# A change to a kernel

A Trainium2 kernel in raw Bass. Each change is traced through the code before it is run; then its result is given, and at the end why.

## The inputs

From the reference program:

~~~python
D_MODEL = 1024
BATCH = 1
SEQ = 512
DEPTH = 1
CHUNK = 64
MEM_LEN = 256
MIX_DIM = D_MODEL
GLA_HEADS = 4
GLA_DV = MIX_DIM // 2 // GLA_HEADS
GLA_DK = GLA_DV // 2
GLA_GATE_RANK = 16
GLA_TAU = 16.0
SB_HEADS = 8
SB_HD = MIX_DIM // 2 // SB_HEADS
SB_BLOCK = 128
MEM_HEADS = 4
MEM_HD = D_MODEL // MEM_HEADS
N_EXPERTS = 32
TOP_K = 4
D_EXPERT = D_MODEL
SWIGLU_LIMIT = 7.0
SWIGLU_ALPHA = 1.702
EXPERT_BLOCK = 128
EPS = 1e-5
Q_G = GLA_HEADS * GLA_DK
V_G = GLA_HEADS * GLA_DV
SB_W = SB_HEADS * SB_HD
IN_SPLITS = (Q_G, Q_G, V_G, GLA_GATE_RANK, V_G, SB_W, SB_W, SB_W)
IN_DIM = sum(IN_SPLITS)
IN_OFFSETS = tuple(int(v) for v in np.cumsum(IN_SPLITS)[:-1])
kernel_name = "hybrid_gla_stickbreak_moe_block"
_drawn_inputs = setup_inputs
def setup_inputs(seed: int = 0) -> dict:
    key = jax.random.key(seed)
    ks = jax.random.split(key, 24)
    def nrm(k, shape, scale):
        return jax.random.normal(k, shape, jnp.float32) * scale
    def gain(k, shape):
        return 1.0 + 0.05 * jax.random.normal(k, shape, jnp.float32)
    L = DEPTH
    return {
        'x': nrm(ks[0], (BATCH, SEQ, D_MODEL), 1.0),
        'mem': nrm(ks[1], (BATCH, MEM_LEN, D_MODEL), 1.0),
        'g_mix': gain(ks[2], (L, D_MODEL)),
        'w_in': nrm(ks[3], (L, D_MODEL, IN_DIM), D_MODEL ** -0.5),
        'w_gla_gate': nrm(ks[4], (L, GLA_GATE_RANK, Q_G), GLA_GATE_RANK ** -0.5),
        'b_gla_gate': nrm(ks[5], (L, Q_G), 0.5),
        'g_gla_head': gain(ks[6], (L, GLA_DV)),
        'w_out': nrm(ks[7], (L, MIX_DIM, D_MODEL), MIX_DIM ** -0.5),
        'g_mem_q': gain(ks[8], (L, D_MODEL)),
        'g_mem_kv': gain(ks[9], (L, D_MODEL)),
        'w_mq': nrm(ks[10], (L, D_MODEL, MEM_HEADS * MEM_HD), D_MODEL ** -0.5),
        'w_mk': nrm(ks[11], (L, D_MODEL, MEM_HEADS * MEM_HD), D_MODEL ** -0.5),
        'w_mv': nrm(ks[12], (L, D_MODEL, MEM_HEADS * MEM_HD), D_MODEL ** -0.5),
        'w_mo': nrm(ks[13], (L, MEM_HEADS * MEM_HD, D_MODEL), (MEM_HEADS * MEM_HD) ** -0.5),
        'g_ffn': gain(ks[14], (L, D_MODEL)),
        'w_router': nrm(ks[15], (L, D_MODEL, N_EXPERTS), D_MODEL ** -0.5),
        'b_router': nrm(ks[16], (L, N_EXPERTS), 0.01),
        'w_gu': nrm(ks[17], (L, N_EXPERTS, D_MODEL, 2 * D_EXPERT), D_MODEL ** -0.5),
        'b_gu': nrm(ks[18], (L, N_EXPERTS, 2 * D_EXPERT), 0.02),
        'w_down': nrm(ks[19], (L, N_EXPERTS, D_EXPERT, D_MODEL), D_EXPERT ** -0.5),
        'b_down': nrm(ks[20], (L, N_EXPERTS, D_MODEL), 0.02),
        'g_final': gain(ks[21], (D_MODEL,)),
    }
def setup_inputs(seed=0):
    import zlib
    import numpy as np
    out = dict(_drawn_inputs(seed))
    spreads = {}
    factors = {'b_gu': 5.846, 'b_down': 6.682}
    for name, (base, spread) in spreads.items():
        noise = np.random.default_rng([zlib.crc32(name.encode()), seed]).standard_normal(out[name].shape)
        drawn = base * np.exp(spread * noise) if base else spread * noise
        out[name] = __import__('jax').numpy.asarray(drawn.astype(out[name].dtype))
    for name, factor in factors.items():
        out[name] = (out[name] * factor).astype(out[name].dtype)
    return out
~~~

## The kernel

This version passes the check below. Parts that the changes do not touch are left out, as marked.

~~~python
from contextlib import ExitStack
import numpy as np
import concourse.bass as bass
from concourse import mybir
F32 = mybir.dt.float32
F32R = mybir.dt.float32r
I32 = mybir.dt.int32
U32 = mybir.dt.uint32
ALU = mybir.AluOpType
ACT = mybir.ActivationFunctionType
AX = mybir.AxisListType
P = 128
T = 512
TT = T // P
D = 1024
KT = D // P
# ... lines 17 to 27 left out
CS = 64
CX = 32
CP = CS + CX
STATIC = 2
BIG = 16
BASE_PAIRS = (E - STATIC) // 2
# ... lines 34 to 36 left out
MAX_PAIRS = (MAX_ITEMS - STATIC) // 2
# ... lines 38 to 44 left out
        self.names, self.bank, self.taker, self.before = [], {}, {}, {}
        self.last, self.next = {}, 0
# ... lines 47 to 49 left out
        self.before[name] = self.last.get(b)
        self.last[b] = name
# ... lines 52 to 76 left out
FINAL = [(0, 0, D), (1, 0, D), (2, 0, D), (3, 0, 512), (3, 512, D)]
def plan_banks():
# ... lines 79 to 105 left out
        for half in range(2):
# ... lines 107 to 118 left out
    for step in ROUTE:
        for part in step[3:] + (step[:3],):
# ... lines 121 to 123 left out
            elif part[0] != "tb":
# ... lines 125 to 131 left out
def build(nc, x, mem, g_mix, w_in, w_gla_gate, b_gla_gate, g_gla_head, w_out, g_mem_q, g_mem_kv,
          w_mq, w_mk, w_mv, w_mo, g_ffn, w_router, b_router, w_gu, b_gu, w_down, b_down, g_final, out):
    plan = plan_banks()
    rows_dram = nc.dram_tensor("rows_scratch", [T, D], F32).ap()
    acc_dram = nc.dram_tensor("acc_scratch", [T + PADS, D], F32).ap()
    with ExitStack() as ctx:
        def sb(name, shape, dt=F32):
            return ctx.enter_context(nc.sbuf_tensor(name, shape, dt))
        def sem(name):
            return ctx.enter_context(nc.semaphore(name))
# ... lines 142 to 145 left out
        X = sb("X", [P, TT, D])
# ... lines 147 to 167 left out
        before = sb("before", [P, P])
# ... lines 169 to 199 left out
        mem_junk = STb[:, 0:D]
# ... lines 201 to 276 left out
        xs = [fl[:, KT * CP * n:KT * CP * (n + 1)].rearrange("p (k c) -> p k c", k=KT) for n in range(2)]
        over_rhs = fl[:, 2 * KT * CP:2 * KT * CP + 16 * 3 * MORE].rearrange("p (n c) -> p n c", n=16)
# ... lines 279 to 283 left out
        no_sums = VGb[:, 0:D]
        sums_at_end = [gu_half for s in (4, 5) for gu_half in (ring[:, s, 0:D], ring[:, s, 2 * D:3 * D])]
# ... lines 286 to 302 left out
        psum = ctx.enter_context(nc.psum_tensor("psum", [P, 8, 512], F32))
        def bank(name):
            return psum[:, plan.bank[name], :]
# ... lines 306 to 341 left out
        s_gzln = sem("gate_log_ready")
        s_loga = sem("log_decay_ready")
        s_kd = sem("decayed_keys_ready")
        s_rgexp = sem("silu_exp_ready")
        s_rgd = sem("silu_gate_ready")
        s_ogr = sem("gla_rstd_ready")
        s_og = sem("gla_rows_ready")
        s_memn = sem("mem_rows_normed")
        s_smax = sem("score_max_ready")
        s_prob = sem("probs_normalized")
        s_rowsout = sem("rows_stored")
        s_accinit = sem("extra_sums_zeroed")
        s_zero = sem("zero_rows_built")
        s_turned = sem("gates_turned")
        s_tout = sem("turned_gates_copied")
        s_x2b = sem("residual_with_bias_ready")
        s_negv = sem("top_value_negated")
        s_gexp = sem("gate_exp_ready")
        s_picks = sem("picks_ready")
        s_gatee = sem("gates_by_expert_ready")
        s_upto = sem("pick_counts_summed")
        s_onehot = sem("tile_pick_onehots_ready")
        s_wrt = sem("router_gain_applied")
        s_r3 = sem("ffn_rstd_ready")
        s_first = sem("first_items_ready")
        s_over = sem("overflow_onehots_ready")
        s_overt = sem("overflow_table_filled")
        s_items = sem("items_ready")
        s_overdone = sem("overflow_rows_in_table")
        s_gidx = sem("gather_index_ready")
        s_xrow = sem("item_rows_gathered")
        s_xt = sem("item_rows_transposed")
        s_m = [sem(f"item_chunk_loaded_{j}") for j in range(8)]
        s_gused = sem("gate_lin_chunk_multiplied")
        s_dused = sem("down_chunk_multiplied")
        s_xs = sem("item_xT_ready")
        s_srow = sem("item_gate_lin_rows_ready")
        s_sgt = sem("item_gate_rows_transposed")
        s_slt = sem("item_lin_rows_transposed")
        s_sgmin = sem("item_gate_clamped")
        s_ltt = sem("item_lin_transposes_taken")
        s_ssig = sem("item_gate_sigmoid_ready")
        s_sact = sem("item_act_ready")
        s_yhi = sem("item_y_hi_ready")
        s_ylo = sem("item_y_lo_ready")
        s_oh = sem("item_slot_tokens_ready")
        s_yrow = sem("extra_y_rows_ready")
        s_rsc = sem("token_tile_spread")
        s_radd = sem("token_tile_added")
        s_sidx = sem("scatter_index_ready")
        s_scat = sem("extra_rows_added")
        s_mstep = sem("item_dve_step")
        s_toki = sem("token_numbers_built")
        s_lastp = sem("last_item_rows_spread")
        s_xfin = sem("last_item_rows_added")
        s_fss = sem("final_square_sum_ready")
        s_fout = sem("final_rows_ready")
        s_out = sem("output_stored")
        class Chain:
            def __init__(self, engine, semaphore):
                self.engine, self.sem, self.n = engine, semaphore, 0
            def inc(self, ins):
                self.n += 1
                ins.then_inc(self.sem, 1)
# ... lines 406 to 458 left out
        def gu_w(c):
            return ring[:, GU_SLOT[c], :].rearrange("p (k c) -> p k c", k=2)
# ... lines 461 to 464 left out
        def last_down_w(c):
            return gu_w(c)[:, :, D:2 * D]
        def gu_rows(e, c):
            return w_gu[0, e, 256 * c:256 * c + 256, :].rearrange("(k p) c -> p k c", p=P)
        def down_rows(e, c):
            return w_down[0, e, 256 * c:256 * c + 256, :].rearrange("(k p) c -> p k c", p=P)
        block = ctx.enter_context(nc.Block())
        @block.sync
        def _(sp):
            for i in range(TT):
                sp.dma_start(X[:, i, :], x[0, i * P:(i + 1) * P, :]).then_inc(s_x[i], 16)
            for n, (s, src, after) in enumerate(LOADS):
                if n == X_AGAIN:
                    for i in range(TT):
                        wait_filled(sp, ("rg", 3))
                        sp.dma_start(X[:, i, :], x[0, i * P:(i + 1) * P, :]).then_inc(s_x[i], 16)
                if after is not None:
                    wait_filled(sp, after)
                if n == 0:
                    sp.dma_start(slot(s)[:, 0:4, :], src[:, 0:4, :]).then_inc(s_qhalf, 16)
                    sp.dma_start(slot(s)[:, 4:8, :], src[:, 4:8, :]).then_inc(s_w[s], 16)
                    sp.dma_start(w_glr[:, :, :], cols(w_in, GLR, 16)).then_inc(s_small, 16)
                    sp.dma_start(w_gate[0:16, :], w_gla_gate[0, :, :]).then_inc(s_small, 16)
                    sp.dma_start(w_gate[16:32, :], w_gla_gate[0, :, :]).then_inc(s_small, 16)
                    sp.dma_start(w_gate[32:33, :], b_gla_gate[0:1, :]).then_inc(s_small, 16)
                    continue
                sp.dma_start(slot(s), src).then_inc(s_w[s], 16)
                if n == 2:
# ... lines 493 to 500 stand in the diff
            for i in range(TT):
# ... lines 502 to 508 stand in the diff
            for c in range(2):
                wait_filled(sp, SLOT_FREED[c // 2])
                load_down(0, c)
            sp.wait_ge(s_xrow, 16)
            wait_filled(sp, SLOT_FREED[1])
            for c in range(2, 4):
# ... lines 515 to 531 stand in the diff
                    load_down(e, c)
            with sp.Fori(1, pairs + 1) as i:
                load_item_gu(2 * i, item(2 * i))
                load_item_down(2 * i - 1, item(2 * i - 1))
                load_item_gu(2 * i + 1, item(2 * i + 1))
                load_item_down(2 * i, item(2 * i))
            d = item(2 * pairs + 1)
            for c in range(4):
                if c == 2:
# ... lines 541 to 547 stand in the diff
                sp.dma_start(out[0, i * P:(i + 1) * P, a:b], xn[:, i, a:b]).then_inc(s_out, 16)
            sp.wait_ge(s_out, 16 * len(FINAL))
        @block.tensor
        def _(pe):
            mm = nc.tensor.matmul
            def begin(name):
                b = plan.before[name]
                if b is not None:
                    wait_emptied(pe, b)
                return bank(name)
            def done(last):
                last.then_inc(s_full, 1)
            def contract_split(dst, lhs, rhs, order=range(KT), before_k=lambda n, k: None, last=True):
                for n, k in enumerate(order):
                    before_k(n, k)
                    for j, (a, b) in enumerate(((0, 0), (0, 1), (1, 0))):
                        ins = mm(dst, lhsT=lhs(a, k), rhs=rhs(b, k), start=n == 0 and j == 0,
                                 stop=n == KT - 1 and j == 2)
                return ins
            def wait_split(name):
                pe.wait_ge(s_chi, split_count(name, 1))
                pe.wait_ge(s_clo, split_count(name, 1))
            pe.wait_ge(s_const, 1)
            pe.wait_ge(s_gain, 64)
            b = begin(("gcols",))
            done(nc.tensor.transpose(b[:, 0:4 * KT], gain_rows, ident[0:4 * KT, 0:4 * KT]))
            def transpose_rows(stage, src, count, tiles_first):
                def transpose(k, i):
                    return nc.tensor.transpose(bank((stage, k))[:, i * P:(i + 1) * P],
                                               src[:, i, k * P:(k + 1) * P], ident[:, :])
# ... lines 578 to 598 left out
            def q_term(j, k, lo_w, lo_x):
                return mm(bank(("qs", j)), lhsT=chunk_part("q", lo_w)[:, k, j * P:(j + 1) * P],
# ... lines 601 to 641 left out
            def fill(g):
# ... lines 643 to 647 left out
                elif kind == "kg":
                    done(contract_split(b[:, 0:256], rows(g[1]), chunk_cols("qg", 256, 256)))
                elif kind in ("vg", "rg"):
                    wait_split(kind)
                    done(contract_split(b, rows(g[1]), chunk_cols(kind, 0, 512)))
                elif kind == "glrT":
                    pe.wait_ge(s_alo, 1)
                    for k in range(KT):
                        for lo in range(2):
                            last = mm(b[0:32, :], lhsT=w_glr_r[:, k, :], rhs=all_rows(lo, k),
                                      start=k == 0 and lo == 0, stop=k == KT - 1 and lo == 1)
                    done(last)
                elif kind == "gz":
                    wait_emptied(pe, ("glrT",))
                    for u in range(2):
                        i = 2 * g[1] + u
                        last = mm(b[:, u * 256:(u + 1) * 256], lhsT=glrT[0:33, i * P:(i + 1) * P],
                                  rhs=w_gate[0:33, :], start=True, stop=True)
                    done(last)
                elif kind == "gs":
                    pe.wait_ge(s_loga, 1)
                    for u in range(2):
                        i = 2 * g[1] + u
                        last = mm(b[:, u * 256:(u + 1) * 256], lhsT=chunk_after[:, :], rhs=log_a[:, i, :],
                                  start=True, stop=True)
                    done(last)
                elif kind == "gend":
                    for j in range(2):
                        for i in range(TT):
                            last = mm(b[:, j * 8 + 2 * i:j * 8 + 2 * i + 2],
# ... lines 678 to 680 left out
                elif kind == "U":
# ... lines 682 to 685 left out
                    for ci, c in enumerate((4 * (u // 2) + u % 2, 4 * (u // 2) + u % 2 + 2)):
                        r = (c % 2) * 64
                        for h in range(4):
                            o = ci * 256 + (h // 2) * P
                            last = mm(b[(h % 2) * 64:(h % 2) * 64 + 64, o:o + P],
# ... lines 691 to 693 left out
                elif kind == "O":
# ... lines 695 to 697 left out
                    for u in range(2):
                        for half in range(2):
                            c = 2 * (2 * tp + u) + half
                            for hh in range(2):
                                o = (u * 2 + hh) * P
                                last = mm(b[half * 64:half * 64 + 64, o:o + P],
# ... lines 704 to 707 left out
                elif kind == "gT":
# ... lines 709 to 712 left out
            def sb_seg(h, i, skip=0):
                bk, col, _ = SB_SEG[i]
                n = T - (i + skip) * P
                return psum[:, 3 * (h % 2) + bk, col + skip * P:col + skip * P + n]
            def sb_scores(p):
                for i in range(TT):
                    for u in range(2):
                        r = 64 * u
                        last = mm(sb_seg(u, i), lhsT=ksT[r:r + 64, p, i * P:(i + 1) * P],
# ... lines 722 to 724 left out
            def sb_suffix(h):
                pe.wait_ge(s_sblo, h + 1)
                for part in (sb_hi[h % 2], sb_lo[h % 2]):
                    for i in range(TT):
                        for i2 in range(i, TT):
                            o = SB_SEG[i2][2]
                            last = mm(sb_seg(h, i, i2 - i), lhsT=(neg_tri_r if i2 == i else neg_ones_r)[:, :],
# ... lines 732 to 734 left out
            def sb_out(p):
                b = begin(("av", p))
                pe.wait_ge(s_sbam, 2 * p + 2)
                for i in range(TT):
                    o = SB_SEG[i][2]
                    for u in range(2):
                        r, c = 64 * u, (2 * p + u) * 64
                        last = mm(b[r:r + 64, i * P:T], lhsT=vs[:, i, c:c + 64],
# ... lines 743 to 765 left out
            def out_part(i, f, first, last):
                for j, (a, b) in enumerate(((0, 0), (0, 1), (1, 0))):
                    ins = mm(bank(("y1", i, 0)), lhsT=(MIX_lo if a else H_hi)[:, f, i * P:(i + 1) * P],
# ... lines 769 to 838 left out
            for hp in range(2):
                for i in range(TT):
                    b = begin(("sc", i, hp))
                    for u in range(2):
                        h = 2 * hp + u
                        for dt in range(2):
                            last = mm(b[:, u * 256:(u + 1) * 256], lhsT=qmT[:, 2 * h + dt, i * P:(i + 1) * P],
# ... lines 846 to 849 left out
            for stage, h in ATTEND:
# ... lines 851 to 858 left out
                else:
                    for mt in range(MT_):
                        wait_emptied(pe, ("pT", h, mt))
                    for dt in range(2):
                        b = begin(("oc", h, dt))
                        for mt in range(MT_):
                            o = h * 256 + dt * P
                            last = mm(b, lhsT=vm[:, mt, o:o + P], rhs=probsT[:, h, mt, :],
                                      start=mt == 0, stop=mt == 1)
                        done(last)
            def keep_clock(n):
                for _ in range(n):
                    mm(psum[:, 2, 0:P], lhsT=ones[:, :], rhs=ident[:, :], start=True, stop=True)
# ... lines 872 to 879 left out
            def route_logits(i):
# ... lines 881 to 883 left out
                for u in range(2):
                    wait_emptied(pe, ("h3", i, u))
                    for k in range(4 * u, 4 * u + 4):
                        last = mm(b[:, 0:E], lhsT=h3T[i % 2][:, k, :], rhs=w_rt[:, k, :], start=k == 0,
                                  stop=k == KT - 1)
                done(last)
            def route_ranks(i):
                b = begin(("rk", i))
                if i > 0:
                    pe.wait_ge(s_upto, i)
                    mm(b[:, 0:E], lhsT=ones[:, :], rhs=picks_upto[:, i - 1, :], start=True, stop=False)
# ... lines 895 to 898 left out
                done(mm(b[:, 0:E], lhsT=before[:, :], rhs=picks[:, i, :], start=i == 0, stop=True))
            def route_table(i):
# ... lines 901 to 904 left out
                for k in range(K):
                    last = mm(b[0:C, 0:2 * E], lhsT=in_slot[i][:, k, :], rhs=pick_rhs[:, K * i + k, 0:2 * E],
# ... lines 907 to 909 left out
            def route_gates():
                b = begin(("tgate",))
                for i in range(TT):
# ... lines 913 to 915 left out
                    for k in range(K):
                        last = mm(b[0:C, 0:E], lhsT=in_slot[i][:, k, :], rhs=pick_rhs[:, K * i + k, 2 * E:3 * E],
                                  start=i == 0 and k == 0, stop=i == TT - 1 and k == K - 1)
                done(last)
            def route(step):
# ... lines 921 to 929 left out
                elif step[0] == "h3":
                    route_transpose(i)
                elif step[0] == "lg":
                    route_logits(i)
                elif step[0] == "rk":
# ... lines 935 to 941 left out
            done(mm(b[:, 0:E], lhsT=ones[:, :], rhs=picks_upto[:, TT - 1, :], start=True, stop=True))
            route_gates()
            def turn_gates():
                for i in range(TT):
                    last = mm(psum[P - E:P, R[1], i * P:(i + 1) * P], lhsT=gate_e[:, i, :], rhs=ident[:, :],
                              start=True, stop=True)
                last.then_inc(s_turned, 1)
            SET = ((3, 4, 5), (0, 1, 2))
            Y = 5
            R = (6, 7)
            LAST_BANKS = ((0, 1), (3, 4), (6, 7), (5, 2))
            LAST_Y = 2
            def x_transpose(t, b, big):
                n = C if big else CS
                per = 4 if big else KT
                for k in range(KT):
                    last = nc.tensor.transpose(psum[:, SET[b][k // per], (k % per) * n:(k % per + 1) * n],
                                               x_rows[0:n, k * P:(k + 1) * P], ident[0:n, 0:n])
                last.then_inc(s_xt, 1)
            def no_wait():
                pass
            def spread_half(i, half, bank, stop=True):
                for term, y in enumerate((y_hi, y_lo)):
                    last = mm(psum[:, bank, :], lhsT=slot_tok[:, half, i * P:(i + 1) * P], rhs=y[:, half, :],
                              start=term == 0, stop=stop and term == 1)
                return last
            def spread_tile(i, stop=True):
                for half in range(2):
                    last = spread_half(i, half, R[half], stop)
                return last
            def spread_bias(i):
                for half in range(2):
                    last = mm(psum[:, R[half], :], lhsT=bias_gates[:, i * P:(i + 1) * P],
                              rhs=bias_rhs[:, half * 512:half * 512 + 512], start=False, stop=True)
                return last
            def spread(i, bias):
                last = spread_tile(i, stop=not bias)
# ... lines 979 to 1002 stand in the diff
                for c in range(4):
                    def before_last():
                        if not spreads:
                            return
                        if c == 0 and big:
                            pe.wait_ge(s_yrow, extras)
                        if c == 1:
                            pe.wait_ge(s_oh, t - 1)
                            pe.wait_ge(s_ylo, t - 1)
                            if bias:
                                pe.wait_ge(s_bd, 16)
                                pe.wait_ge(s_tout, 1)
                        if c >= 1:
                            pe.wait_ge(s_radd, 2 * t - 6 + c)
                    if c == 3:
                        if not isinstance(t, int) or t > 0:
# ... lines 1019 to 1034 stand in the diff
                pe.wait_ge(s_srow, t + 1)
                for u in range(2):
                    for p in range(4):
                        o = u * 512 + p * P
                        last = nc.tensor.transpose(psum[:, SET[b][u], p * P:(p + 1) * P], gl_rows[b][:, o:o + P],
                                                   ident[:, :])
                    if u == 0 and big:
                        for p in range(4):
                            o = 1024 + p * P
                            last = nc.tensor.transpose(psum[:, SET[b][2], p * P:(p + 1) * P], gl_rows[b][:, o:o + P],
                                                       ident[:, :])
                    last.then_inc((s_sgt, s_slt)[u], 1)
            def down_main(b, c, w, to=Y, before_half=no_wait):
                act_m = gate_t[b][:, 0:512].rearrange("p (b h c) -> p b h c", b=4, h=2)
                for k2 in range(2):
                    f = 2 * c + k2
                    if k2 == 1:
                        before_half()
                    for half in range(2):
                        h = (half if b == 0 else 1 - half) * CS
                        last = mm(psum[h:h + CS, to, :], lhsT=act_m[:, f % 4, f // 4, :],
                                  rhs=w[:, k2, half * 512:half * 512 + 512], start=f == 0, stop=f == KT - 1)
                return last
            def down_extra(b, c, to):
                act_x = gate_t[b][:, 512:768].rearrange("p (b h c) -> p b h c", b=4, h=2)
                for k2 in range(2):
                    f = 2 * c + k2
                    for q in range(4):
                        last = mm(psum[CX * q:CX * q + CX, to, 0:256], lhsT=act_x[:, f % 4, f // 4, :],
                                  rhs=down_w(c)[:, k2, q * 256:q * 256 + 256], start=f == 0, stop=f == KT - 1)
                return last
            def down(t, b, big, extra_to=SET[1][2], spreads=False):
# ... lines 1067 to 1069 left out
                for c in range(4):
                    pe.wait_ge(s_m[c], 16 * t + 16)
                    before_half = tile_free if c == 0 else no_wait
                    if not big:
                        last = down_main(b, c, down_w(c), Y, before_half)
                    elif c % 2 == 0:
# ... lines 1076 to 1093 left out
            for n in range(16):
                h = n % 2 * CS
                last = mm(psum[h:h + CS, SET[0][1], 0:3 * MORE], lhsT=over_slot[:, n, 0:CS], rhs=over_rhs[:, n, :],
# ... lines 1097 to 1103 left out
            pairs = pe.value_load(pairs_less_1_i[0:1, 0:1], min_val=BASE_PAIRS - 1, max_val=MAX_PAIRS - 1) + 1
# ... lines 1105 to 1111 left out
                pe.wait_ge(s_ylo, t - 1)
                down(t - 1, 1, True)
                rows_transpose(t, 0, False)
                gate_lin(t + 1, 1, True, spreads=True, extras=i + 1)
                x_transpose(t + 2, 0, False)
                pe.wait_ge(s_ylo, t)
                down(t, 0, False, spreads=True)
                rows_transpose(t + 1, 1, True)
            with pe.Fori(1, pairs) as i:
                pair(i)
            t = small(pairs)
            x_transpose(t + 1, 1, False)
            pe.wait_ge(s_ylo, t - 1)
            pe.wait_ge(s_radd, 2 * t - 3)
            down(t - 1, 1, True)
            turn_gates()
            rows_transpose(t, 0, False)
            gate_lin(t + 1, 1, False, more=False, spreads=True, bias=True)
            pe.wait_ge(s_ylo, t)
            def tile_free():
                pe.wait_ge(s_radd, 2 * t)
            for c in range(4):
                if c == 2:
                    rows_transpose(t + 1, 1, False)
                pe.wait_ge(s_m[c], 16 * t + 16)
                down_main(0, c, down_w(c), Y, tile_free if c == 0 else no_wait).then_inc(s_dused, 1)
                if c == 0:
                    spread(3, True)
            pe.wait_ge(s_sact, t + 2)
# ... lines 1141 to 1147 stand in the diff
                mm(psum[:, 0, 0:P], lhsT=ones[:, :], rhs=ident[:, :], start=True, stop=True)
            for n, (i, half) in enumerate(LAST_ORDER):
                if n == 0:
                    pe.wait_ge(s_ylo, t + 2)
                if n == 2:
                    pe.wait_ge(s_ylo, t + 3)
                spread_half(i, half, LAST_BANKS[i][half]).then_inc(s_lastp, 1)
        @block.scalar
        def _(act):
            ch = Chain(act, s_act)
            go = nc.scalar.activation
            nc.scalar.preload_act_table_set("natural_log_exp_and_others")
            for n, g in enumerate((g_mix, g_mem_q, g_mem_kv, g_ffn)):
                act.dma_start(gain_rows[n * KT:(n + 1) * KT, :],
                              g[0, :].rearrange("(k p) -> k p", p=P)).then_inc(s_gain, 16)
            def took(name, ins):
                assert plan.taker[name] == "act"
                ch_took[0] += 1
                assert plan.emptied(name) == ch_took[0], name
                ins.then_inc(s_act_took, 1)
            ch_took = [0]
            def power_half(dst, src, n):
                ch.link(go(dst, src, ACT.Ln, bias=eps_col[:, :], scale=1.0 / n))
                return go(dst, dst, ACT.Exp, scale=-0.5)
            def norm_rows(base, col):
                for i in range(TT):
                    base(i)
                    ch.link(go(xn[:, i, :], X[:, i, :], ACT.Square, accum_out=ssq[:, col + i:col + i + 1]))
                    ch.link(power_half(rstd[:, col + i:col + i + 1], ssq[:, col + i:col + i + 1], D))
# ... lines 1177 to 1179 left out
            for i in range(TT):
                act.wait_ge(s_x[i], 16)
                ch.link(go(xn[:, i, :], X[:, i, :], ACT.Square, accum_out=ssq[:, i:i + 1]))
                power_half(rstd[:, i:i + 1], ssq[:, i:i + 1], D).then_inc(s_r0, 1)
# ... lines 1184 to 1224 left out
            def fill(g):
# ... lines 1226 to 1230 left out
                elif kind == "vg":
                    took(g, go(vg[:, g[1], :], b, ACT.Copy))
                elif kind == "gs":
                    took(g, go(kd[:, 2 * g[1]:2 * g[1] + 2, :].rearrange("p i c -> p (i c)"), b, ACT.Exp))
                elif kind == "gend":
# ... lines 1236 to 1261 left out
            def sb_log(h):
# ... lines 1263 to 1265 left out
                ch.inc(go(w[:, 0:512], psum[:, b0, :], ACT.Abs))
                ch.link(go(w[:, 512:SB_COLS].rearrange("p (a b) -> p a b", a=2),
                           psum[:, b0 + 1:b0 + 3, 0:384], ACT.Abs))
# ... lines 1269 to 1273 left out
            def sb_exp(h):
# ... lines 1275 to 1277 left out
                ch.inc(go(w[:, 0:512], psum[:, b0, :], ACT.Exp))
                go(w[:, 512:SB_COLS].rearrange("p (a b) -> p a b", a=2), psum[:, b0 + 1:b0 + 3, 0:384],
# ... lines 1280 to 1327 left out
            ch.link(power_half(rstd[:, 12:14], ssq[:, 12:14], D))
# ... lines 1329 to 1391 left out
            def rstd_3(i):
                act.wait_ge(s_res, TT + i + 1)
                ch.link(go(xn[:, i, :], X[:, i, :], ACT.Square, accum_out=ssq[:, 8 + i:9 + i]))
                power_half(rstd[:, 8 + i:9 + i], ssq[:, 8 + i:9 + i], D).then_inc(s_r3, 1)
            def rows_3(i):
                act.wait_ge(s_r3, i + 1)
                go(xn[:, i, :], X[:, i, :], ACT.Copy, scale=rstd[:, 8 + i:9 + i]).then_inc(s_xn, 1)
            def h3_out(i, u=1):
                wait_filled(act, ("h3", i, u))
                if i >= 2:
                    wait_filled(act, ("lg", i - 2))
                took(("h3", i, u), go(h3T[i % 2][:, 4 * u:4 * u + 4, :].rearrange("p k t -> p (k t)"),
                                      bank(("h3", i, u)), ACT.Copy))
            def gate_exp(i):
                act.wait_ge(s_negv, i + 1)
                go(gate4[:, i, :], top_v[:, i, 0:K], ACT.Exp, bias=neg_v0[:, i:i + 1],
                   accum_out=gsum[:, i:i + 1]).then_inc(s_gexp, 1)
            rstd_3(0)
            h3_out(0)
            rows_3(0)
            rstd_3(1)
            gate_exp(0)
            h3_out(1)
            rows_3(1)
            rstd_3(2)
            gate_exp(1)
            h3_out(2)
            rows_3(2)
            rstd_3(3)
            h3_out(3, 0)
            h3_out(3)
            rows_3(3)
            gate_exp(2)
            gate_exp(3)
# ... lines 1426 to 1432 stand in the diff
                ins.then_inc(s_srow, 1)
            def sigmoid(t, b, big):
                act.wait_ge(s_sgmin, t + 1)
                n = KT * (CP if big else CS)
                go(sig_t[b][:, 0:n], gate_t[b][:, 0:n], ACT.Sigmoid, scale=ALPHA).then_inc(s_ssig, 1)
            def y_high(t, b, to=5):
                act.wait_ge(s_dused, 4 * t + 4)
                for h in range(2):
                    at = slice(h * CS, h * CS + CS)
                    ins = go(y_hi[at, h if b == 0 else 1 - h, :], psum[at, to, :], ACT.Copy, scale=gate_col[b][at, :])
                ins.then_inc(s_yhi, 1)
            act.wait_ge(s_rowsout, 16 * TT)
            rows_copy(0, 0, True)
            sigmoid(0, 0, True)
            rows_copy(1, 1, True)
            y_high(0, 0)
            sigmoid(1, 1, True)
            act.wait_ge(s_items, 1)
            pairs = act.value_load(pairs_less_1_i[0:1, 0:1], min_val=BASE_PAIRS - 1, max_val=MAX_PAIRS - 1) + 1
            with act.Fori(1, pairs) as i:
                rows_copy(2 * i, 0, False)
                y_high(2 * i - 1, 1)
                sigmoid(2 * i, 0, False)
                rows_copy(2 * i + 1, 1, True)
                y_high(2 * i, 0)
                sigmoid(2 * i + 1, 1, True)
            rows_copy(2 * pairs, 0, False)
            y_high(2 * pairs - 1, 1)
            sigmoid(2 * pairs, 0, False)
            rows_copy(2 * pairs + 1, 1, False)
            sigmoid(2 * pairs + 1, 1, False)
            y_high(2 * pairs, 0)
            act.wait_ge(s_dused, 8 * pairs + 8)
            for half in range(2):
                at = slice((1 - half) * CS, (2 - half) * CS)
                go(y_hi[at, half, :], psum[at, 2, :], ACT.Copy, scale=gate_col[1][at, :]).then_inc(s_yhi, 1)
            nc.scalar.preload_act_table_set("natural_log_exp_and_others")
            for i in range(TT):
                act.wait_ge(s_xfin, (3, 4, 6, 8)[i])
                ch.link(go(xn[:, i, :], X[:, i, :], ACT.Square, accum_out=ssq[:, i:i + 1]))
                power_half(rstd[:, i:i + 1], ssq[:, i:i + 1], D).then_inc(s_fss, 1)
        @block.vector
        def _(dve):
# ... lines 1476 to 1531 left out
            def sb_softplus(h):
# ... lines 1533 to 1535 left out
                ch.inc(v.scalar_tensor_tensor(s_[:, 0:512], psum[:, b0, :], 0.0, w[:, 0:512],
                                              ALU.max, ALU.add))
                v.scalar_tensor_tensor(s_[:, 512:SB_COLS].rearrange("p (a b) -> p a b", a=2),
                                       psum[:, b0 + 1:b0 + 3, 0:384], 0.0,
# ... lines 1540 to 1564 left out
            def fill(g):
# ... lines 1566 to 1571 left out
                elif kind == "glrT":
                    took(g, v.tensor_copy(glrT[0:32, :], b[0:32, :]))
                elif kind == "qg":
                    took(g, v.tensor_scalar(qg[:, g[1], :], b, 0.125, None, ALU.mult))
                elif kind == "vg":
                    took(g, v.tensor_copy(vg[:, g[1], :], b))
                elif kind == "rg":
                    took(g, v.tensor_copy(rg[:, g[1], :], b))
                elif kind == "O":
# ... lines 1581 to 1587 left out
                elif kind == "kg":
                    took(g, v.tensor_copy(kg[:, g[1], :], b[:, 0:256]))
                elif kind == "gz":
# ... lines 1591 to 1597 left out
                elif kind == "U":
                    u = g[1]
                    prev = ("U", u - 1)
                    for step in range(4):
# ... lines 1602 to 1618 left out
                        elif step == 3:
# ... lines 1620 to 1941 left out
                ch.inc(v.tensor_tensor(over_rhs[:, :, 2 * MORE:3 * MORE], in_more,
                                       gate4.rearrange("p i k -> p (i k)").unsqueeze(2)
                                       .broadcast_to([P, 16, MORE]), ALU.mult))
                v.tensor_tensor(over_slot, iota_c.unsqueeze(1).broadcast_to([P, 16, C]),
                                pick_slot.unsqueeze(2).broadcast_to([P, 16, C]), ALU.is_equal)\
                    .then_inc(s_over, 1)
            def overflow_out():
                dve.wait_ge(s_overt, 1)
                ch.link(v.tensor_copy(over_table[0:CS, :], psum[CS:P, 4, 0:3 * MORE]))
                ch.link(v.tensor_tensor(over_table[0:CS, :], over_table[0:CS, :], psum[0:CS, 4, 0:3 * MORE], ALU.add))
                b = over_table
                dst = rows_out(b, E, MORE)
                ch.inc(v.tensor_copy(extra_row[:, dst], acc_f[CS:C, dst]))
                tokens_out(dst)
                ch.link(gates_of(b[:, 2 * MORE:3 * MORE], dst))
                dve.sem_inc(s_overdone, 1)
            STEPS = 5
            dve.sem_inc(s_radd, 1)
            class Steps:
                def __init__(self, t):
                    self.t, self.n = t, 0
                def link(self, ins):
                    self.n += 1
                    ins.then_inc(s_mstep, 1)
                    dve.wait_ge(s_mstep, STEPS * self.t + self.n)
                def finish(self):
                    assert self.n == STEPS
            BANK = (3, 0)
# ... lines 1970 to 1976 stand in the diff
                        ins = v.tensor_tensor(xs[b][:, 4 * u:4 * u + 4, 0:C],
                                              psum[:, BANK[b] + u, 0:4 * C].rearrange("p (k c) -> p k c", k=4),
                                              gains[:, 4 * u:4 * u + 4, :].broadcast_to([P, 4, C]), ALU.mult)
                else:
                    ins = v.tensor_tensor(xs[b][:, :, 0:CS], psum[:, BANK[b], :].rearrange("p (k c) -> p k c", k=KT),
                                          gains.broadcast_to([P, KT, CS]), ALU.mult)
                ins.then_inc(s_xs, 1)
            def expert(t):
                return dve.value_load(item_expert[0:1, bass.ds(t, 1)], min_val=0, max_val=E - 1)
            def column(t):
                return dve.value_load(item_col[0:1, bass.ds(t, 1)], min_val=0, max_val=COLS - 1)
            def columns(st, t, b, e, col):
                st.link(v.tensor_copy(bias_col[b], bguT[:, :, bass.ds(e, 1)].rearrange("p f o -> p (f o)")))
                st.link(v.tensor_copy(col_row[b], tab[:, bass.ds(col, 1), :].rearrange("p o q -> p (o q)")))
            def add_bias(b, u, to, big):
                bias = bias_col[b][:, 8 * u:8 * u + 8].rearrange("p (h b) -> p b h", h=2).unsqueeze(3)
                ins = v.tensor_tensor(to[:, 0:512].rearrange("p (b h c) -> p b h c", b=4, h=2),
                                      psum[:, BANK[b] + u, :].rearrange("p (b h c) -> p b h c", b=4, h=2),
                                      bias.broadcast_to([P, 4, 2, CS]), ALU.add)
                if big:
                    turned = psum[:, BANK[b] + 2, :].rearrange("p (b u h c) -> p u b h c", b=4, u=2, h=2)
                    for half in range(2):
                        ins = v.tensor_tensor(to[:, 512:768].rearrange("p (b h c) -> p h b c", b=4, h=2)[:, half, :, :],
                                              turned[:, u, :, half, :],
                                              bias[:, :, half, :].broadcast_to([P, 4, CX]), ALU.add)
                return ins
            def activate(st, t, b, big):
                n = KT * (CP if big else CS)
# ... lines 2005 to 2023 left out
            def y_out(t, b, big, bank=5, extra=2):
                if big:
# ... lines 2026 to 2028 left out
                    elif t > 0:
                        dve.wait_ge(s_scat, 16 * t)
                    for q in range(4):
                        ins = v.tensor_scalar(y_extra[:, q * 256:q * 256 + 256], psum[CX * q:CX * q + C - CS, extra, 0:256],
# ... lines 2033 to 2035 left out
                for h in range(2):
                    at = slice(h * CS, h * CS + CS)
                    half = h if b == 0 else 1 - h
                    ins = v.scalar_tensor_tensor(y_lo[at, half, :], psum[at, bank, :], gate_col[b][at, :],
                                                 y_hi[at, half, :].bitcast(F32), ALU.mult, ALU.subtract)
                ins.then_inc(s_ylo, 1)
            def add_tile(t, i):
                dve.wait_ge(s_rsc, 2 * t + i + 1)
                v.tensor_tensor(X[:, i, :], X[:, i, :], psum[:, 6:8, :].rearrange("p a b -> p (a b)"), ALU.add)\
# ... lines 2045 to 2048 left out
            for b in range(2):
                ch.inc(v.memset(xs[b][:, :, C:CP], 0.0))
# ... lines 2051 to 2064 left out
            pairs = dve.value_load(pairs_less_1_i[0:1, 0:1], min_val=BASE_PAIRS - 1, max_val=MAX_PAIRS - 1) + 1
# ... lines 2066 to 2096 left out
            with dve.Fori(1, pairs) as i:
                pair(i)
            xT_out(2 * pairs + 1, 1, False)
            dve.wait_ge(s_turned, 1)
            v.tensor_copy(gates_T, psum[P - E:P, 7, :]).then_inc(s_tout, 1)
            t = small(pairs)
# ... lines 2103 to 2115 left out
            for half in range(2):
                dve.wait_ge(s_yhi, t + 2 + half)
                at = slice((1 - half) * CS, (2 - half) * CS)
                v.scalar_tensor_tensor(y_lo[at, half, :], psum[at, 2, :], gate_col[1][at, :],
                                       y_hi[at, half, :].bitcast(F32), ALU.mult, ALU.subtract).then_inc(s_ylo, 1)
            dve.wait_ge(s_radd, 2 * t + 5)
            def add_last(n):
# ... lines 2123 to 2126 left out
                v.tensor_tensor(X[:, i, o:o + 512], X[:, i, o:o + 512], psum[:, bank, :], ALU.add).then_inc(s_xfin, 1)
# ... lines 2128 to 2141 left out
        def _(pool):
# ... lines 2143 to 2243 left out
            pairs = pool.value_load(pairs_less_1_i[0:1, 0:1], min_val=BASE_PAIRS - 1, max_val=MAX_PAIRS - 1) + 1
            with pool.Fori(2, pairs) as i:
# ... lines 2246 to 2248 left out
            rows_in(2 * pairs + 1, column(2 * pairs + 1), CS)
            rows_add(pairs, column(2 * pairs - 1))
            pool.wait_ge(s_scat, 16 * pairs + 16)
# ... lines 2252 to 2254 left out
def kernel(**inputs):
# ... lines 2256 to 2263 left out
    args.append(nc.dram_tensor("out", (1, T, D), F32, kind="ExternalOutput").ap())
# ... lines 2265 to 2267 left out
~~~

## The check

Each version is built for the chip and then run in the instruction-level simulator with its race detector on. The run must end, and the outputs must be finite and agree with the reference within bounds. A version can fail by a data race, a semaphore race, a deadlock, NaN or inf, wrong values, a read of memory that it has not written, or a refusal by the build. The simulator fills memory that was never written with NaN and refuses most reads of bytes that still belong to an earlier tile. The race detector takes semaphore waits and drains, with what follows from them, as order. Queue order serves between TensorE's matmuls and transposes, except in the row-tile case below; on another engine it does not order a compute instruction's write after an earlier compute instruction's read, whatever the distance. It also counts as data races, when nothing orders them, two engines on one PSUM bank and 32-partition quadrant, reads included; two matmuls from different row tiles of one tiling mode into one bank and quadrant; and two Pool instructions in which different Q7 cores both read or both write the same 16 partitions, the cores being counted from each operand's start partition. A wait on an engine's compute instruction covers its earlier compute instructions. Most reads of SBUF or PSUM bytes last written under another tensor's name are refused, padding included.

## Change 1, to the kernel above

~~~diff
--- before.py
+++ after.py
@@ -493,8 +493,8 @@
                     sp.dma_start(gcols[:, 4 * KT:4 * KT + 1],
                                  g_gla_head[0, :].rearrange("(p a) -> p a", a=1)).then_inc(s_ghead, 16)
                     sp.dma_start(bgu_rows, b_gu[0, :, :]).then_inc(s_bgu, 16)
-            def load_gu(e, c):
-                sp.dma_start(gu_w(c), gu_rows(e, c)).then_inc(s_m[4 + c], 16)
+            def load_gu(e, c, k2):
+                sp.dma_start(gu_w(c)[:, k2, :], gu_rows(e, c)[:, k2, :]).then_inc(s_m[4 + c], 16)
             def load_down(e, c):
                 sp.dma_start(down_w(c), down_rows(e, c)).then_inc(s_m[c], 16)
             sp.wait_ge(s_zero, 1)
@@ -502,7 +502,8 @@
                 sp.dma_start(acc_dram[i * P:(i + 1) * P, :], no_sums).then_inc(s_accinit, 16)
             for c in range(4):
                 wait_filled(sp, SLOT_FREED[GU_SLOT[c]])
-                load_gu(0, c)
+                load_gu(0, c, 0)
+                load_gu(0, c, 1)
             for i in range(TT):
                 sp.wait_ge(s_xn, 2 * TT + i + 1)
                 sp.dma_start(rows_dram[i * P:(i + 1) * P, :], xn[:, i, :]).then_inc(s_rowsout, 16)
@@ -515,17 +516,17 @@
                 load_down(0, c)
             sp.dma_start(bias_rows, b_down[0]).then_inc(s_bd, 16)
             sp.dma_start(g_fin, g_final.rearrange("(a d) -> a d", a=1).broadcast_to([P, D])).then_inc(s_gfin, 16)
-            for c in range(4):
-                sp.wait_ge(s_gused, c + 1)
-                load_gu(1, c)
+            for k in range(KT):
+                sp.wait_ge(s_gused, k + 1)
+                load_gu(1, k // 2, k % 2)
             sp.wait_ge(s_items, 1)
             pairs = sp.value_load(pairs_less_1_i[0:1, 0:1], min_val=BASE_PAIRS - 1, max_val=MAX_PAIRS - 1) + 1
             def item(t):
                 return sp.value_load(item_expert[0:1, bass.ds(t, 1)], min_val=0, max_val=E - 1)
             def load_item_gu(t, e):
-                for c in range(4):
-                    sp.wait_ge(s_gused, 4 * t - 4 + c + 1)
-                    load_gu(e, c)
+                for k in range(KT):
+                    sp.wait_ge(s_gused, KT * t - KT + k + 1)
+                    load_gu(e, k // 2, k % 2)
             def load_item_down(t, e):
                 for c in range(4):
                     sp.wait_ge(s_dused, 4 * t - 4 + c + 1)
@@ -541,7 +542,7 @@
                     sp.wait_ge(s_scat, 16 * pairs + 16)
                     for i in range(TT):
                         sp.dma_start(sums_at_end[i], acc_dram[i * P:(i + 1) * P, :]).then_inc(s_x[i], 16)
-                sp.wait_ge(s_gused, 8 * pairs + 4 + c + 1)
+                sp.wait_ge(s_gused, 2 * KT * pairs + KT + 2 * c + 2)
                 sp.dma_start(last_down_w(c), down_rows(d, c)).then_inc(s_m[4 + c], 16)
             for n, (i, a, b) in enumerate(FINAL):
                 sp.wait_ge(s_fout, n + 1)
@@ -979,24 +980,20 @@
                 if bias:
                     last = spread_bias(i)
                 last.then_inc(s_rsc, 1)
-            def gate_lin_main(b, c, before_last=no_wait):
-                for k2 in range(2):
-                    k = 2 * c + k2
-                    for u in range(2):
-                        if (k2, u) == (1, 1):
-                            before_last()
-                        for half in range(2):
-                            h = half * CS
-                            a = u * D + half * 512
-                            last = mm(psum[h:h + CS, SET[b][u], :], lhsT=xs[b][:, k, 0:CS], rhs=gu_w(c)[:, k2, a:a + 512],
-                                      start=k == 0, stop=k == KT - 1)
+            def gate_lin_main(b, k, before_last=no_wait):
+                for u in range(2):
+                    if u == 1:
+                        before_last()
+                    for half in range(2):
+                        h = half * CS
+                        a = u * D + half * 512
+                        last = mm(psum[h:h + CS, SET[b][u], :], lhsT=xs[b][:, k, 0:CS], rhs=gu_w(k // 2)[:, k % 2, a:a + 512],
+                                  start=k == 0, stop=k == KT - 1)
                 return last
-            def gate_lin_extra(b, c):
-                for k2 in range(2):
-                    k = 2 * c + k2
-                    for q in range(4):
-                        last = mm(psum[CX * q:CX * q + CX, SET[b][2], :], lhsT=xs[b][:, k, CS:CP],
-                                  rhs=gu_w(c)[:, k2, q * 512:q * 512 + 512], start=k == 0, stop=k == KT - 1)
+            def gate_lin_extra(b, k):
+                for q in range(4):
+                    last = mm(psum[CX * q:CX * q + CX, SET[b][2], :], lhsT=xs[b][:, k, CS:CP],
+                              rhs=gu_w(k // 2)[:, k % 2, q * 512:q * 512 + 512], start=k == 0, stop=k == KT - 1)
                 return last
             def gate_lin(t, b, big, more=True, spreads=False, bias=False, extras=None):
                 pe.wait_ge(s_xs, t + 1)
@@ -1019,16 +1016,24 @@
                             pe.wait_ge(s_sact, t)
                         if more:
                             pe.wait_ge(s_xrow, 16 * t + 32)
-                    pe.wait_ge(s_m[4 + c], 16 * t + 16)
+                    k = 2 * c
+                    pe.wait_ge(s_m[4 + c], 32 * t + 16)
                     if not big:
-                        last = gate_lin_main(b, c, before_last)
-                    elif c % 2 == 0:
-                        gate_lin_main(b, c, before_last)
-                        last = gate_lin_extra(b, c)
+                        gate_lin_main(b, k).then_inc(s_gused, 1)
+                        pe.wait_ge(s_m[4 + c], 32 * t + 32)
+                        gate_lin_main(b, k + 1, before_last).then_inc(s_gused, 1)
+                    elif c == 0:
+                        gate_lin_main(b, k)
+                        pe.wait_ge(s_m[4 + c], 32 * t + 32)
+                        gate_lin_main(b, k + 1, before_last)
+                        gate_lin_extra(b, k).then_inc(s_gused, 1)
+                        gate_lin_extra(b, k + 1).then_inc(s_gused, 1)
                     else:
-                        gate_lin_extra(b, c)
-                        last = gate_lin_main(b, c, before_last)
-                    last.then_inc(s_gused, 1)
+                        gate_lin_extra(b, k)
+                        gate_lin_main(b, k).then_inc(s_gused, 1)
+                        pe.wait_ge(s_m[4 + c], 32 * t + 32)
+                        gate_lin_main(b, k + 1, before_last)
+                        gate_lin_extra(b, k + 1).then_inc(s_gused, 1)
                     if spreads and c >= 1:
                         spread(c - 1, bias)
             def rows_transpose(t, b, big):
@@ -1141,7 +1146,7 @@
             def tiles_free():
                 pe.wait_ge(s_radd, 2 * t + 1)
             for c in range(4):
-                pe.wait_ge(s_m[4 + c], 16 * t + 48)
+                pe.wait_ge(s_m[4 + c], 32 * t + 80)
                 down_main(1, c, last_down_w(c), LAST_Y, tiles_free if c == 0 else no_wait).then_inc(s_dused, 1)
             pe.wait_ge(s_oh, t + 2)
             for _ in range(8):
@@ -1426,7 +1431,7 @@
             nc.scalar.preload_act_table_set("sigmoid_and_others")
             BANK = (3, 0)
             def rows_copy(t, b, big):
-                act.wait_ge(s_gused, 4 * t + 4)
+                act.wait_ge(s_gused, KT * t + KT)
                 ins = go(gl_rows[b][:, 0:1024].rearrange("p (a b) -> p a b", a=2), psum[:, BANK[b]:BANK[b] + 2, :], ACT.Copy)
                 if big:
                     ins = go(gl_rows[b][:, 1024:1536], psum[:, BANK[b] + 2, :], ACT.Copy)
@@ -1970,7 +1975,7 @@
             def xT_out(t, b, big):
                 dve.wait_ge(s_xt, t + 1)
                 if not isinstance(t, int) or t > 1:
-                    dve.wait_ge(s_gused, 4 * t - 4)
+                    dve.wait_ge(s_gused, KT * t - KT)
                 gains = gcols[:, 3 * KT:4 * KT].unsqueeze(2)
                 if big:
                     for u in range(2):
~~~

### Trace

1. The hunks, in order.
- `load_gu` takes `k2` and moves half a chunk, `gu_w(c)[:, k2, :]`, with 16 increments on `s_m[4 + c]`.
- The item 0 loads become two calls per chunk, back to back.
- The item 1 loads and `load_item_gu` run over `k` in 0..7, each waiting on `s_gused`.
- The final down load wait becomes `2 * KT * pairs + KT + 2 * c + 2`.
- `gate_lin_main` and `gate_lin_extra` take a single `k`; they use PSUM banks `SET[b]`, `xs[b]` and `gu_w(k // 2)`.
- `gate_lin` waits on `s_m[4 + c]` at `32 * t + 16` and `32 * t + 32`, and increments `s_gused` once per `k`.
- The last item's wait becomes `32 * t + 80`.
- `rows_copy` and `xT_out` rescale their `s_gused` counts to `KT`.

2. Shapes of the half load. `gu_w(c)` is `[P, 2, cols]` by `"p (k c) -> p k c", k=2`, and `gu_rows(e, c)` is `[P, 2, 2048]` from 256 rows split as `(k p)`. Indexing `k2` gives `[128, 2048]` on both sides, partitions outermost with contiguous rows. Chunk c half `k2` holds contraction rows 256c + 128·k2 onward, which is block k = 2c + k2. The matmul reads `gu_w(k // 2)[:, k % 2, a:a + 512]`: for k = 5 that is chunk 2, half 1. The mapping agrees, and the operands stay legal.

3. Counts on `s_gused`. Does every path of `gate_lin` give 8 increments per item?
- Small: one after each `gate_lin_main`, so two per c and 8 in all.
- Big, c = 0: two, on `gate_lin_extra(b, 0)` and `gate_lin_extra(b, 1)`.
- Big, c = 1, 2, 3: one on `gate_lin_main(b, k)` and one on `gate_lin_extra(b, k + 1)`.
The total is 8 in both cases. Each kth increment follows both the main and the extra reads of half k: at c = 0 extra k comes after main k, and at c ≥ 1 extra k comes before main k. PE matmuls complete in program order by the Trainium skill's TensorE page, so the increment covers them.

4. Consumers of `s_gused`.
- Item 1 half k waits for k + 1, meaning item 0's half k is used.
- Item t in `load_item_gu` waits for 8t − 8 + k + 1: for t = 2, k = 0 this is 9, the first half of item 1. For k = 7 it is 16, the last half of item 1.
- `rows_copy(0)` waits for 8; `xT_out(2)` waits for 8, all of item 0, which used the same `xs[0]`.
- The final down load waits for 16·pairs + 8 + 2c + 2. Item 2·pairs + 1 starts at 8(2·pairs + 1) = 16·pairs + 8, and chunk c is done 2c + 2 later.
These counts match. Any use of `s_gused` in left-out lines cannot be judged from the print.

5. Totals on `s_m[4 + c]`. Items 0 to 2·pairs + 1 are 2·pairs + 2 items with 32 each. With t = 2·pairs, the total is 32t + 64. The final down load adds 16, giving 32t + 80, which equals the new wait. Each item t ends at 32t + 32, the second wait. The totals are consistent.

6. Order inside `gate_lin` against the PSUM guards. `before_last` used to run at `(k2, u) == (1, 1)` and now runs at u == 1 of `gate_lin_main(b, k + 1)`, the same place. At c = 0 with a big item, the wait on `s_yrow` inside it still precedes the first `gate_lin_extra`, so bank `SET[b][2]` is not started earlier. `start=k == 0` and `stop=k == KT - 1` are unchanged. Extra k = 2 at c = 1 has `start` false, after k = 0 and 1 at c = 0. No new bank exposure appears here.

7. The intermediate wait. Can `pe.wait_ge(s_m[4 + c], 32 * t + 16)` pass before the first half has landed? Take t = 0, c = 0. The sync engine issues:
`load_gu(0, c, 0)`
`load_gu(0, c, 1)`
with nothing between. Both call `.then_inc(s_m[4 + c], 16)`, so two DMAs are in flight on one semaphore. The PE wait is for 16 of an eventual 32. The Trainium skill's DMA page states that a semaphore's 16 are made of separate increments of engines that finish independently, that two DMAs in flight sharing a semaphore can let an early wait pass on the later one's increments, and that nothing orders DMAs across the 16 engines. For example, if PE reaches the wait with both still in flight, 10 increments from half 0 and 6 from half 1 meet it with six engines' share of half 0 not written.

8. Does something else hold the second DMA back at t = 0? The only earlier wait is `wait_filled(sp, SLOT_FREED[GU_SLOT[c]])`, before both. No sync wait on `s_m[4 + c]` stands between them, and PE has no role in issuing the second. The overlap is therefore open on every run of this code.

9. Later items. For item 1, half 0 is issued after `s_gused` reaches 1 and half 1 after it reaches 2. Those are increments of item 0's consumption; neither shows that item 1's half 0 has landed. The wait at 32 + 16 = 48 has the same ambiguity. For t = 2, halves wait for 9 and 10 and the PE wait is 80, again ambiguous. The last ordinary item repeats it at 32t + 16.

10. The old form, for comparison of the protocol: one DMA per chunk gave 16 per item, and the next load into that chunk waited on `s_gused` for the previous use, which itself followed the wait for 16t + 16. Only one DMA per semaphore was in flight. The second waits at 32t + 32 keep that property, since they ask for every issued increment; the 32t + 16 waits do not. Elsewhere the q load splits its halves onto two semaphores, `s_qhalf` and `s_w[s]`, so it lacks this ambiguity.

11. Weighing. Counts, shapes, mapping and PSUM order hold, and no wait lacks its increments, so no deadlock is found. The fault is the wait at `32 * t + 16`, met first at item 0, chunk 0, which increments from either of two unordered DMAs can satisfy. The unordered read of `gu_w(0)[:, 0, :]` follows from it, but the primary fault is the ambiguous semaphore wait, present on every schedule. The forecast is a semaphore race.

Verdict before the run: it fails with a semaphore race (chance of passing: 6 in 100).

### Result

The version failed with a semaphore race.

~~~text
SemaphoreRace: PE (I-3248) waits for semaphore $180 item_chunk_loaded_4 >= 48, which can be met by SP (I-148) (incremented it to 48) and also by SP (I-150) (incremented it to 64): on hardware the wait may pass after either.
~~~

## Trying a fix

Step 9 found this: `item_chunk_loaded_4` is `s_m[4]`, and 48 is 32 * 1 + 16 for item 1, chunk 0. I-148 and I-150 fit its half loads, reaching 48 and 64. Each half needs its own semaphore; waiting for both halves would abandon the split.

~~~diff
--- before.py
+++ after.py
@@ -372,5 +372,5 @@
         s_xrow = sem("item_rows_gathered")
         s_xt = sem("item_rows_transposed")
-        s_m = [sem(f"item_chunk_loaded_{j}") for j in range(8)]
+        s_m = [sem(f"item_chunk_loaded_{j}") for j in range(12)]
         s_gused = sem("gate_lin_chunk_multiplied")
         s_dused = sem("down_chunk_multiplied")
@@ -495,5 +495,5 @@
                     sp.dma_start(bgu_rows, b_gu[0, :, :]).then_inc(s_bgu, 16)
             def load_gu(e, c, k2):
-                sp.dma_start(gu_w(c)[:, k2, :], gu_rows(e, c)[:, k2, :]).then_inc(s_m[4 + c], 16)
+                sp.dma_start(gu_w(c)[:, k2, :], gu_rows(e, c)[:, k2, :]).then_inc(s_m[4 + 4 * k2 + c], 16)
             def load_down(e, c):
                 sp.dma_start(down_w(c), down_rows(e, c)).then_inc(s_m[c], 16)
@@ -1018,12 +1018,12 @@
                             pe.wait_ge(s_xrow, 16 * t + 32)
                     k = 2 * c
-                    pe.wait_ge(s_m[4 + c], 32 * t + 16)
+                    pe.wait_ge(s_m[4 + c], 16 * t + 16)
                     if not big:
                         gate_lin_main(b, k).then_inc(s_gused, 1)
-                        pe.wait_ge(s_m[4 + c], 32 * t + 32)
+                        pe.wait_ge(s_m[8 + c], 16 * t + 16)
                         gate_lin_main(b, k + 1, before_last).then_inc(s_gused, 1)
                     elif c == 0:
                         gate_lin_main(b, k)
-                        pe.wait_ge(s_m[4 + c], 32 * t + 32)
+                        pe.wait_ge(s_m[8 + c], 16 * t + 16)
                         gate_lin_main(b, k + 1, before_last)
                         gate_lin_extra(b, k).then_inc(s_gused, 1)
@@ -1032,5 +1032,5 @@
                         gate_lin_extra(b, k)
                         gate_lin_main(b, k).then_inc(s_gused, 1)
-                        pe.wait_ge(s_m[4 + c], 32 * t + 32)
+                        pe.wait_ge(s_m[8 + c], 16 * t + 16)
                         gate_lin_main(b, k + 1, before_last)
                         gate_lin_extra(b, k + 1).then_inc(s_gused, 1)
@@ -1147,5 +1147,5 @@
                 pe.wait_ge(s_radd, 2 * t + 1)
             for c in range(4):
-                pe.wait_ge(s_m[4 + c], 32 * t + 80)
+                pe.wait_ge(s_m[4 + c], 16 * t + 48)
                 down_main(1, c, last_down_w(c), LAST_Y, tiles_free if c == 0 else no_wait).then_inc(s_dused, 1)
             pe.wait_ge(s_oh, t + 2)
~~~

Each half load now adds 16 per item to its own semaphore, and its next load follows `s_gused`, which follows the wait for the previous one. The final down load still adds to `s_m[4 + c]`: 16 * (t + 2) + 16 is 16 * t + 48. The risks are four more semaphores against the 256 on the core, of which some are reserved, and a left-out line that counts `s_gused` or `s_m` in the old way. Both look small. Chance of passing: 85 in 100.

The patched version passed the check.

The pass confirms that separate semaphores for the two halves remove the reported race, and no data race or deadlock showed behind it; the patched version was not run on a chip. It cures the fault: PE can still start on half 0 before half 1 has landed, so no overlap is given up, only four more semaphores taken. The pass also bears out the forecast's sum for the final down load. That each half needs its own semaphore, and that waiting for both halves would abandon the split, is too strong: one wait for `32 * t + 32` before the first matmul on a chunk would also be safe. It would give up only PE's early start on half 0; the halves would still be released one by one where the code does so now.

## Why change 1 failed

A wait for a count that needs increments of DMAs still in flight is safe only if the increments it does not count are ordered after the wait, or after those it counts. By the Trainium skill's DMA page, engines finish independently, so a wait that counts only the first of two DMAs in flight on one semaphore breaks this; it reports stale data read so on trn2. Before the change, one DMA filled a chunk, and its next load followed an `s_gused` that came after the wait for it.

The trace in hindsight. Step 7 gave the rule and step 9 the reported wait.

Step 10 is false in "The second waits at 32t + 32 keep that property". In a small item, and in a big one for c ≥ 1, `s_gused` rises after half k, before that wait. Half 0 of item t + 1 may then be issued while half 1 of item t is in flight, and help reach 32t + 32. The waits at c = 0 of a big item and in the last item escape; after the last item no half load follows, and the final down load waits for both halves to be used. No run reported these waits; the patched version removes them.

Step 3's "at c ≥ 1 extra k comes before main k" is false for k = 3, 5, 7, where main comes first; its conclusion stands.

Step 11's "met first at item 0, chunk 0" is not what the run reported: the message names item 1. Why item 0 is not reported is not shown.

To carry over. When one load is split into two DMAs on one semaphore, check for every wait that each increment it does not count is ordered after the wait or after the increments it counts. Two DMAs in flight may share a semaphore if every wait asks for both in full and the next DMA on it is issued only after such a wait; a wait for one of them alone needs a semaphore of its own.
